# A change to a kernel

A Trainium2 kernel in raw Bass. Each change is traced through the code before it is run; then its result is given, and at the end why.

## The inputs

From the reference program:

~~~python
D_MODEL = 1024
BATCH = 1
SEQ = 512
DEPTH = 2
A_WIDTH = D_MODEL // 2
A_GROUPS = 4
A_GROUP_DIM = A_WIDTH // A_GROUPS
A_CHUNK = 128
HEAD_DIM = 64
B_HEADS = (D_MODEL // 2) // HEAD_DIM
B_KV_HEADS = 2
B_HPG = B_HEADS // B_KV_HEADS
B_WIDTH = B_HEADS * HEAD_DIM
KV_WIDTH = B_KV_HEADS * HEAD_DIM
N_BRANCH = 3
L_CMP = 32
STRIDE_CMP = 16
L_SEL = 64
N_SEL = 16
WINDOW = 256
QBLK = 128
SPLIT_SIZES = (A_WIDTH, A_WIDTH, B_WIDTH, KV_WIDTH, KV_WIDTH, KV_WIDTH, KV_WIDTH, KV_WIDTH, KV_WIDTH, B_HEADS * N_BRANCH)
IN_WIDTH = sum(SPLIT_SIZES)
POOL_WINDOWS = (2, 4, 8, 16)
POOL_GROUPS = 4
POOL_GROUP_DIM = D_MODEL // POOL_GROUPS
N_EXPERT_GROUPS = 4
EXPERTS_PER_GROUP = 8
D_EXPERT = 256
TOP_K_EXPERTS = 2
N_EVEN = (DEPTH + 1) // 2
N_ODD = DEPTH // 2
EPS = 1e-6
NEG_INF = -1e30
FORCE_SCORE = 1e4
kernel_name = 'hybrid_gmlp_nsa_pool_hmoe'
_drawn_inputs = setup_inputs
def setup_inputs(seed: int = 0) -> dict:
    key = jax.random.key(seed)
    keys = iter(jax.random.split(key, 32))
    def nrm(shape, scale):
        return jax.random.normal(next(keys), shape, jnp.float32) * scale
    def gain(shape, noise=0.05):
        return 1.0 + noise * jax.random.normal(next(keys), shape, jnp.float32)
    E, O, L = N_EVEN, N_ODD, DEPTH
    NG, EPG, F = N_EXPERT_GROUPS, EXPERTS_PER_GROUP, D_EXPERT
    return {
        'x': nrm((BATCH, SEQ, D_MODEL), 1.0),
        'mix_norm_even': gain((E, D_MODEL)),
        'w_in': nrm((E, D_MODEL, IN_WIDTH), D_MODEL ** -0.5),
        'a_v_gain': gain((E, A_GROUPS, A_GROUP_DIM)),
        'a_w_s': nrm((E, A_GROUPS, A_CHUNK, A_CHUNK), 0.5 * A_CHUNK ** -0.5),
        'a_b_s': gain((E, A_GROUPS, A_CHUNK), 0.1),
        'q_gain': gain((E, HEAD_DIM)),
        'k_gain': gain((E, N_BRANCH, HEAD_DIM)),
        'cmp_pe': nrm((E, L_CMP, HEAD_DIM), 0.5),
        'w_cmp_k': nrm((E, L_CMP, HEAD_DIM, HEAD_DIM), (L_CMP * HEAD_DIM) ** -0.5),
        'w_cmp_v': nrm((E, L_CMP, HEAD_DIM, HEAD_DIM), (L_CMP * HEAD_DIM) ** -0.5),
        'w_out': nrm((E, D_MODEL, D_MODEL), D_MODEL ** -0.5),
        'mix_norm_odd': gain((O, D_MODEL)),
        'w_pool': nrm((O, POOL_GROUPS, POOL_GROUP_DIM, POOL_GROUP_DIM), POOL_GROUP_DIM ** -0.5),
        'b_pool': nrm((O, POOL_GROUPS, POOL_GROUP_DIM), 0.01),
        'pool_scale': gain((O, D_MODEL), 0.1),
        'ffn_norm': gain((L, D_MODEL)),
        'w_router_group': nrm((L, D_MODEL, NG), D_MODEL ** -0.5),
        'b_router_group': nrm((L, NG), 0.01),
        'w_router_expert': nrm((L, D_MODEL, NG, EPG), D_MODEL ** -0.5),
        'b_router_expert': nrm((L, NG, EPG), 0.01),
        'w_exp_gate': nrm((L, NG, EPG, D_MODEL, F), D_MODEL ** -0.5),
        'w_exp_up': nrm((L, NG, EPG, D_MODEL, F), D_MODEL ** -0.5),
        'w_exp_down': nrm((L, NG, EPG, F, D_MODEL), F ** -0.5),
    }
def setup_inputs(seed=0):
    import zlib
    import numpy as np
    out = dict(_drawn_inputs(seed))
    spreads = {}
    factors = {'a_v_gain': 3.126,
     'k_gain': 3.462,
     'b_pool': 4.148,
     'b_router_group': 3.554,
     'b_router_expert': 2.988}
    for name, (base, spread) in spreads.items():
        noise = np.random.default_rng([zlib.crc32(name.encode()), seed]).standard_normal(out[name].shape)
        drawn = base * np.exp(spread * noise) if base else spread * noise
        out[name] = __import__('jax').numpy.asarray(drawn.astype(out[name].dtype))
    for name, factor in factors.items():
        out[name] = (out[name] * factor).astype(out[name].dtype)
    return out
~~~

## The kernel

This version passes the check below. Parts that the changes do not touch are left out, as marked.

~~~python
import concourse.bass as bass
from concourse import mybir
from contextlib import ExitStack
F32 = mybir.dt.float32
BF16 = mybir.dt.bfloat16
I32 = mybir.dt.int32
ALU = mybir.AluOpType
ACT = mybir.ActivationFunctionType
AX = mybir.AxisListType.X
P = 128
D = 1024
SEQ = 512
NB = SEQ // P
KD = D // P
NEG = -1e30
EPS = 1e-6
HD = 64
NH = 8
LAYERS = 2
# ... lines 20 to 28 left out
def build(nc, t):
    ctx = ExitStack()
    with ctx:
        def sb(name, cols, dt=F32, parts=P):
            return ctx.enter_context(nc.sbuf_tensor(name, [parts, cols], dt))
        def sem(name):
            return ctx.enter_context(nc.semaphore(name))
        def sems(name, n):
            return [sem(f"{name}{i}") for i in range(n)]
        X = sb("x_rows", NB * D)
        NORM = sb("norm", 2 * NB * D)
        TMP = sb("tmp", 6144)
        W0 = sb("w_pair0", 12288)
        W1 = sb("w_pair1", 12288)
        R = sb("rest", 8192)
        ident = sb("ident", P)
# ... lines 45 to 47 left out
        earlier = sb("earlier", P, BF16)
# ... lines 49 to 60 left out
        psum_row = small[:, 64:128]
        coef = small[:, 128:192]
# ... lines 63 to 66 left out
        q_gain = sb("q_gain", 1)
# ... lines 68 to 90 left out
        ps = [ctx.enter_context(nc.psum_tensor(f"ps{i}", [P, 2, 512], F32)) for i in range(4)]
        def bank(i):
            return ps[i // 2][:, i % 2, :]
# ... lines 94 to 97 left out
        xT = NORM[:, 4096:8192].rearrange("p (k t) -> p k t", k=KD)
        YL = NORM[:, :].rearrange("p (k b d) -> p k b d", k=2, b=NB)
        wcmp = NORM[:, 0:4096].rearrange("p (w l e) -> p w l e", w=2, l=32)
        win = [W1[:, i * 4096:(i + 1) * 4096] for i in range(2)]
        kv = W1[:, 8192:11264].rearrange("p (b c) -> p b c", b=NB)
        ws_raw = W1[:, 11264:11776].rearrange("p (g s) -> p g s", g=4)
        wsT = W1[:, 11776:12288].rearrange("p (g t) -> p g t", g=4)
# ... lines 105 to 127 stand in the diff
        hid = TMP[:, 3328:3584]
        hidT = TMP[:, 3584:3840].rearrange("p (j t) -> p j t", j=2)
        ys = [TMP[:, 3840 + s * 1024:4864 + s * 1024] for s in range(2)]
        gu = [w.rearrange("p (a m n) -> p a m n", a=2, m=2) for w in (W0[:, 0:8192], W1[:, 0:8192], NORM[:, :])]
        dn = [w.rearrange("p (a n) -> p a n", a=2) for w in (W0[:, 8192:12288], W1[:, 8192:12288], R[:, 0:4096])]
        w_pool = R[:, 4096:6144].rearrange("p (c e) -> p c e", c=8)
        band = R[:, 6144:6656].rearrange("p (g t) -> p g t", g=4)
        band0 = R[:, 6656:7168].rearrange("p (g t) -> p g t", g=4)
        spill = spill_t[:, :].rearrange("p (g t) -> p g t", g=4)
        pool_b = R[:, 7168:8192]
        pool_sc = R[:, 0:1024]
        gain_v = gains[:, :].rearrange("p (n k) -> p n k", n=4)
        wg_rows = t["w_exp_gate"].rearrange("l g e (p k) f -> (l g e) p (k f)", k=KD)
        wu_rows = t["w_exp_up"].rearrange("l g e (p k) f -> (l g e) p (k f)", k=KD)
# ... lines 142 to 148 stand in the diff
            br, b, _ = un
            return b + 1 - first_key(br, b)
        s_x = sems("x_loaded", NB)
        s_w = sems("win_loaded", len(CH))
# ... lines 153 to 157 left out
        s_wout = sem("wout_loaded")
# ... lines 159 to 165 left out
        s_xs = sems("norm_rows", NB)
# ... lines 167 to 182 left out
        s_mta = sem("mix_evac_act")
# ... lines 184 to 186 left out
        s_cz = sem("cmp_pads")
        s_cm = sem("cmp_done")
# ... lines 189 to 197 left out
        s_cs = sem("cmp_scores")
        s_c1 = sem("cmp_shifted")
        s_c2 = sem("cmp_exp")
# ... lines 201 to 208 stand in the diff
        s_pt = sem("probs_transposed")
# ... lines 210 to 216 stand in the diff
        s_op = sem("out_proj_done")
        s_x1 = sem("mixer_added")
# ... lines 219 to 229 left out
        s_xg = sems("gathered", 2)
        s_xp = sem("slots_transposed")
        s_xe = sem("slotsT_ready")
        s_gul = sems("gate_up_loaded", 3)
        s_dnl = sems("down_loaded", 3)
# ... lines 235 to 240 left out
        s_yr = sem("expert_rows_ready")
        s_yo = sems("expert_rows_stored", 2)
# ... lines 243 to 260 stand in the diff
        s_cb = sem("experts_added")
        s_pt2 = sem("pooled")
# ... lines 263 to 307 left out
        def _(sp):
# ... lines 309 to 317 left out
            def load_win(ch):
                _, c0, n = CH[ch]
                dst = win[ch % 2][:, 0:KD * n].rearrange("p (k n) -> p k n", k=KD)
                src = t["w_in"][0].rearrange("(p k) n -> p k n", k=KD)[:, :, c0:c0 + n]
# ... lines 322 to 340 left out
            sp.dma_start(rb[:, :, 0:4], t["b_router_group"].unsqueeze(0).to_broadcast([P, LAYERS, 4])).then_inc(s_small, 16)
            sp.dma_start(rb[:, :, 4:36], t["b_router_expert"].rearrange("l g e -> l (g e)").unsqueeze(0)
                          .to_broadcast([P, LAYERS, 32])).then_inc(s_small, 16)
            sp.dma_start(v_gain, t["a_v_gain"].rearrange("o g d -> o (g d)").to_broadcast([P, 512])).then_inc(s_small, 16)
            sp.dma_start(kc_gain[:, :], t["k_gain"][0, 0:1, :].to_broadcast([P, HD])).then_inc(s_small, 16)
            with nc.allow_non_contiguous_dma(reason="a few columns of small vectors"):
                for h in range(2):
                    r = slice(HD * h, HD * h + HD)
                    sp.dma_start(q_gain[r, :], t["q_gain"].rearrange("o d -> d o")).then_inc(s_small, 16)
                    sp.dma_start(k_gain[r, :], t["k_gain"][0, 1:3, :].rearrange("r d -> d r")).then_inc(s_small, 16)
                sp.dma_start(b_s[:, :], t["a_b_s"][0].rearrange("g t -> t g")).then_inc(s_small, 16)
                for h in range(2):
                    sp.dma_start(pe[HD * h:HD * h + HD, :], t["cmp_pe"][0].rearrange("l d -> d l")).then_inc(s_small, 16)
# ... lines 354 to 357 left out
            for ch in range(2, len(CH)):
                sp.wait_ge(s_pj, 4 * (ch - 1))
                load_win(ch)
                if ch == 2:
                    sp.wait_ge(s_tp, 2 * NB)
                    for w, name in enumerate(("w_cmp_k", "w_cmp_v")):
                        for g in range(2):
# ... lines 365 to 371 stand in the diff
                    sp.wait_ge(s_op, 2 * NB)
                    load_gate_up(0, 1, (0,))
# ... lines 374 to 396 left out
                if l == 0:
# ... lines 398 to 402 left out
                    sp.dma_start(pool_sc, t["pool_scale"].to_broadcast([P, D])).then_inc(s_poolw, 16)
# ... lines 404 to 407 left out
                with sp.Fori(1, OVER_PAIRS + 1) as j:
                    with sp.If(n_over + 1 > j):
                        for a in range(2):
# ... lines 411 to 422 stand in the diff
                for b in range(NB):
                    for k in range(2):
# ... lines 425 to 434 left out
        def _(pool):
            g = nc.gpsimd
            count = [0]
            def link(ins):
                count[0] += 1
                ins.then_inc(s_gp, 1)
                pool.wait_ge(s_gp, count[0])
# ... lines 442 to 453 left out
            pool.sem_inc(s_const, 1)
# ... lines 455 to 470 left out
            pool.sem_inc(s_const, 1)
            pool.wait_ge(s_hm, 1)
            g.memset(cmp_in[0][:, :, 31:32], 0.0).then_inc(s_cz, 1)
            g.memset(cmp_in[1][:, :, 31:32], 0.0).then_inc(s_cz, 1)
            pool.wait_ge(s_small, SMALL)
# ... lines 476 to 490 stand in the diff
                        out=buf, out_offset=None, in_=norm_dram,
                        in_offset=bass.IndirectOffsetOnAxis(ap=index, axis=0),
# ... lines 493 to 500 left out
                for i in range(2):
                    gather_rows(xg[i], gather_at[:, i:i + 1]).then_inc(s_xg[i], 16)
                for i in range(MAIN + 1):
                    if i + 2 < MAIN:
                        pool.wait_ge(s_xp, pair(l, i))
                        gather_rows(xg[i % 2], gather_at[:, i + 2:i + 3]).then_inc(s_xg[i % 2], 16)
                    if i:
                        pool.wait_ge(s_yr, 2 * pair(l, i - 1))
                        scatter_rows(ys[(i - 1) % 2], scatter_at[:, i - 1:i]).then_inc(s_yo[(i - 1) % 2], 16)
                for k in range(2):
                    pool.wait_ge(s_yo[k], 16 * buffer_fill(l, MAIN - 1))
                pool.sem_inc(s_main, 1)
                n_over = pool.value_load(over_tab[0:1, MAX_OVER:MAX_OVER + 1], min_val=0, max_val=OVER_PAIRS)
                with pool.Fori(1, OVER_PAIRS + 1) as j:
                    with pool.If(n_over + 1 > j):
                        g.tensor_copy(gather_now[:, :], gather_at[:, bass.ds(j + (MAIN - 1), 1)]).then_inc(v_ix[l], 1)
                        g.tensor_copy(scatter_now[:, :], scatter_at[:, bass.ds(j + (MAIN - 1), 1)]).then_inc(v_ix[l], 1)
# ... lines 518 to 524 stand in the diff
                pool.sem_inc(s_all, 1)
            pool.wait_ge(s_x1, 2 * NB)
            for s in range(2):
                g.memset(xg[s], 0.0).then_inc(s_zero, 1)
# ... lines 529 to 545 left out
            pool.sem_inc(s_pool0, 1)
# ... lines 547 to 549 left out
            scale = pool_sc.rearrange("p (g e) -> p g e", g=4)
# ... lines 551 to 559 left out
        def _(act):
            a = nc.scalar
            count = [0]
            def link(ins):
                count[0] += 1
                ins.then_inc(s_av, 1)
                act.wait_ge(s_av, count[0])
            def norm(n):
# ... lines 568 to 574 left out
                for b in (0, 2):
                    a.activation(xs[:, b, :], x3[:, b, :], ACT.Copy,
                                 scale=rstd[:, n * NB + b:n * NB + b + 1]).then_inc(s_xs[b], 1)
            def norm_evac(n):
                for b in range(NB):
                    act.wait_ge(s_tp, 2 * NB * TN[n] + 2 * b + 2)
                    for k in range(4):
                        ins = a.activation(xT[:, 4 + k, b * P:(b + 1) * P],
                                           bank(2 * (b % 2) + 1)[:, k * P:(k + 1) * P], ACT.Copy,
                                           scale=gain_v[:, n, 4 + k:5 + k])
# ... lines 585 to 590 left out
            def proj_tile(ch, b):
                i = 4 * ch + b
                act.wait_ge(s_pj, i + 1)
                src = bank(4 + i % 4)
                if ch == 0:
                    a.activation(q[:, b, :].rearrange("p (i g d) -> p g i d", i=4, g=2),
                                 src.rearrange("p (g i d) -> p g i d", g=2, i=4), ACT.Copy).then_inc(s_pe_, 1)
                elif ch == 1:
                    a.activation(kv[:, b, 0:512], src, ACT.Copy).then_inc(s_pe_, 1)
                elif ch == 2:
                    a.activation(kv[:, b, 512:768], src[:, 0:256], ACT.Copy)
                    a.activation(gate[:, b * 24:(b + 1) * 24], src[:, 256:280], ACT.Exp, scale=-1.0).then_inc(s_pe_, 1)
                elif ch == 3:
                    a.activation(v[:, b, :], src, ACT.Gelu).then_inc(s_pe_, 1)
                else:
                    a.activation(u[:, b, :], src, ACT.Gelu).then_inc(s_pe_, 1)
# ... lines 607 to 612 left out
            a.activation(sq2[:, 0], kv[:, :, 256:384], ACT.Square).then_inc(s_hs, 1)
            a.activation(sq2[:, 1], kv[:, :, 512:640], ACT.Square).then_inc(s_hs, 1)
            act.wait_ge(s_hm, 1)
            a.activation(hstd[:, :], hsq[:, :], ACT.Sqrt).then_inc(s_hd, 1)
            for b in range(NB):
                proj_tile(3, b)
            act.wait_ge(s_pe_, 16)
            a.activation(squares2.rearrange("p (b c) -> p b c", b=NB), v, ACT.Square).then_inc(s_vs, 1)
            act.wait_ge(s_vm, 1)
# ... lines 622 to 631 stand in the diff
            a.activation(csq[0:HD, 1:2], csq[0:HD, 0:1], ACT.Sqrt).then_inc(s_k3, 1)
            q_out(0)
            q_out(1)
            proj_tile(4, 1)
            q_out(2)
            q_out(3)
            proj_tile(4, 2)
# ... lines 639 to 660 stand in the diff
            banks_done = 0
            exps(0)
            exps(1)
            for n, un in enumerate(UNITS):
                nb = key_blocks(un)
                if nb > 2:
                    act.wait_ge(s_pt, banks_done + 2)
                    a.activation(pT[:, n % 2, 2:nb], bank(5)[:, 0:256 * (nb - 2)]
                                 .rearrange("p (a h t) -> p a h t", h=2, t=P), ACT.Copy).then_inc(s_pa, 1)
# ... lines 670 to 676 stand in the diff
                act.wait_ge(s_r1, l + 1)
                a.activation(rt["expo"], rt["exin"], ACT.Exp).then_inc(s_r2, 1)
            def experts(l):
                n = 1 + 2 * l
                def slots_out():
                    for k in range(4):
                        ins = a.activation(xgT[:, k, :], bank(0)[:, k * P:(k + 1) * P], ACT.Copy,
                                           scale=gain_v[:, n, k:k + 1])
                    return ins
                def silu():
                    return a.activation(sg, bank(2)[:, 0:FE], ACT.Silu)
                def hidden_out():
                    return a.activation(hidT, bank(3)[:, 0:2 * P].rearrange("p (j t) -> p j t", j=2), ACT.Copy)
                def rows_out(i):
# ... lines 691 to 693 left out
                    a.activation(ys[i % 2][:, 0:512], bank(4), ACT.Copy).then_inc(s_yr, 1)
                act.wait_ge(s_xp, pair(l, 0))
                slots_out().then_inc(s_xe, 1)
                for i in range(MAIN):
# ... lines 698 to 700 left out
                    silu().then_inc(s_sil, 1)
                    if i + 1 < MAIN:
                        act.wait_ge(s_xp, pair(l, i + 1))
                        slots_out().then_inc(s_xe, 1)
# ... lines 705 to 707 left out
                    hidden_out().then_inc(s_he, 1)
                rows_out(MAIN - 1)
                act.wait_ge(s_main, l + 1)
# ... lines 711 to 724 stand in the diff
            experts(0)
            norm(2)
            for c in range(1, KD, 2):
                act.wait_ge(s_pt2, c + 1)
                a.activation(xT[:, c, :], bank(c), ACT.Copy, scale=gain_v[:, 2, c:c + 1]).then_inc(s_p2a, 1)
# ... lines 730 to 734 left out
        def _(dve):
            ve = nc.vector
            count = [0]
            def link(ins):
                count[0] += 1
                ins.then_inc(s_dv, 1)
                dve.wait_ge(s_dv, count[0])
            def tt(out, in0, in1, op):
                return ve.tensor_tensor(out, in0, in1, op)
            def bc(ap, axis, shape):
                return ap.unsqueeze(axis).to_broadcast(shape)
# ... lines 746 to 776 left out
            for r in range(2):
                c0 = 256 + 256 * r
# ... lines 779 to 783 left out
            dve.wait_ge(s_cz, 2)
            for r in range(2):
                dve.wait_ge(s_mt, 1 + r)
                link(ve.tensor_copy(rawT[:, r, :], bank(r)))
                dve.sem_inc(s_mtv, 1)
                for half in range(2):
                    src = rawT[:, r, 16 * half:16 * half + 496].rearrange("p (n j) -> p j n", j=16)
# ... lines 791 to 795 left out
            ve.tensor_scalar(vsq[:, :], vsq[:, :], 1.0 / P, EPS, ALU.mult, ALU.add).then_inc(s_vm, 1)
            dve.wait_ge(s_vd, 1)
            link(ve.reciprocal(vrstd[:, :], vstd[:, :]))
            for b in range(NB):
                vv = v[:, b, :].rearrange("p (g d) -> p g d", g=4)
                tt(vv, vv, bc(vrstd[:, 4 * b:4 * b + 4], 2, [P, 4, P]), ALU.mult).then_inc(s_vn, 1)
            dve.wait_ge(s_cm, 1)
            ve.tensor_copy(kcn[0:32, 0:HD], bank(2)[0:32, 0:HD])
            link(ve.tensor_copy(kcn[32:64, 0:HD], bank(3)[32:64, 0:HD]))
# ... lines 805 to 814 stand in the diff
            link(ve.reciprocal(csq[0:HD, 2:3], csq[0:HD, 1:2]))
            link(ve.tensor_scalar(kcn[0:HD, 0:HD], kcn[0:HD, 0:HD], csq[0:HD, 2:3], None, ALU.mult))
            link(tt(kcn[0:HD, 0:HD], kcn[0:HD, 0:HD], kc_gain[0:HD, :], ALU.mult))
            ve.tensor_copy(kcn[0:HD, HD:2 * HD], kcn[0:HD, 0:HD]).then_inc(s_kn, 1)
            dve.wait_ge(s_kt, 1)
            ve.tensor_copy(kcT[0:64, :], bank(2)[0:64, 0:32])
            ve.tensor_copy(kcT[64:128, :], bank(2)[64:128, 32:64]).then_inc(s_kv, 1)
            dve.wait_ge(s_mt, 7)
            dve.wait_ge(s_vg, NB)
# ... lines 824 to 834 stand in the diff
            tt(scf, scf, bc(cmax[:, :], 2, [P, NB * NH, 32]), ALU.subtract).then_inc(s_c1, 1)
            dve.wait_ge(s_c2, 1)
            link(ve.tensor_reduce(csum[:, :], scf[:, :, 0:31], AX, ALU.add))
            for b in range(NB):
                ins = tt(sc[:, b], sc[:, b], bc(c_01[:, b], 1, [P, NH, 32]), ALU.mult)
            link(ins)
            link(ve.reciprocal(csum[:, :], csum[:, :]))
            g4 = gate[:, :].rearrange("p (b h r) -> p b h r", b=NB, h=NH)
            link(tt(csum[:, :].rearrange("p (b h) -> p b h", b=NB), csum[:, :].rearrange("p (b h) -> p b h", b=NB),
                    g4[:, :, :, 0], ALU.mult))
            tt(scf, scf, bc(csum[:, :], 2, [P, NB * NH, 32]), ALU.mult).then_inc(s_c3, 1)
            dve.wait_ge(s_c4, 1)
            ve.tensor_copy(pcT[:, 0:4, :], bank(2).rearrange("p (j t) -> p j t", j=4)).then_inc(s_c5, 1)
            dve.wait_ge(s_pe_, 20)
            for gg in range(4):
                dve.wait_ge(s_zd, gg + 1)
                uu = u[:, :, gg * P:(gg + 1) * P]
                ve.scalar_tensor_tensor(uu, bank(4 + gg).rearrange("p (c d) -> p c d", c=NB), b_s[:, gg:gg + 1],
                                        uu, ALU.add, ALU.mult).then_inc(s_ya, 1)
            def maxes(n):
                width = P * key_blocks(UNITS[n])
# ... lines 856 to 887 stand in the diff
                dve.wait_ge(s_op, i + 1)
                dst = x3[:, i // 2, (i % 2) * 512:(i % 2) * 512 + 512]
                tt(dst, dst, bank(i), ALU.add).then_inc(s_x1, 1)
            def route(l):
                lgt = rt["lgt"].rearrange("p (b c) -> p b c", b=NB)
                dve.wait_ge(s_lg, l + 1)
                link(tt(lgt, bank(4)[:, 0:144].rearrange("p (b c) -> p b c", b=NB),
# ... lines 895 to 974 left out
            def experts(l):
                n = 1 + 2 * l
                def slots_out():
                    return tt(xgT[:, 4:8, :], bank(1).rearrange("p (k t) -> p k t", k=4),
                              bc(gain_v[:, n, 4:8], 2, [P, 4, P]), ALU.mult)
                def hidden():
                    return tt(hid, sg, bank(2)[:, FE:2 * FE], ALU.mult)
                def rows_out(i):
# ... lines 983 to 985 left out
                    ve.tensor_copy(ys[i % 2][:, 512:1024], bank(5)).then_inc(s_yr, 1)
                dve.wait_ge(s_xp, pair(l, 0))
                slots_out().then_inc(s_xe, 1)
                for i in range(MAIN):
# ... lines 990 to 992 left out
                    hidden().then_inc(s_h, 1)
                    if i + 1 < MAIN:
                        dve.wait_ge(s_xp, pair(l, i + 1))
                        slots_out().then_inc(s_xe, 1)
# ... lines 997 to 999 left out
                dve.wait_ge(s_main, l + 1)
# ... lines 1001 to 1012 stand in the diff
                                                 ALU.mult, ALU.add))
                    ve.scalar_tensor_tensor(x3[:, b, :], YL[:, 1, b, :], weight[:, 4 + b:5 + b], x3[:, b, :],
                                            ALU.mult, ALU.add).then_inc(s_cb, 1)
# ... lines 1016 to 1020 left out
            for c in range(0, KD, 2):
                dve.wait_ge(s_pt2, c + 1)
                ve.tensor_scalar(xT[:, c, :], bank(c), gain_v[:, 2, c:c + 1], None, ALU.mult).then_inc(s_p2v, 1)
            for b in range(NB):
# ... lines 1025 to 1027 left out
                tt(xb, xb, ps[b][:, :, :], ALU.add).then_inc(s_x3, 1)
# ... lines 1029 to 1033 left out
        def _(pe_):
            te = nc.tensor
            mm = te.matmul
# ... lines 1037 to 1085 left out
            ins.then_inc(s_cm, 1)
# ... lines 1087 to 1094 left out
            te.transpose(bank(2)[:, 0:64], kcn[0:64, :], ident[0:64, 0:64]).then_inc(s_kt, 1)
            pe_.wait_ge(s_mta, 1)
            transpose_blocks(bank(0), q, 2 * P)
            pe_.wait_ge(s_mta, 2)
            transpose_blocks(bank(1), q, 3 * P)
            pe_.wait_ge(s_ws, 16)
            for gg in range(4):
                ins = te.transpose(bank(3)[:, gg * P:(gg + 1) * P], ws_raw[:, gg, :], ident[:, :])
            ins.then_inc(s_mt, 1)
            project(4, 2)
            pe_.wait_ge(s_kv, 1)
            transpose_blocks(bank(2), kv, 256)
# ... lines 1107 to 1196 stand in the diff
                    ins = mm(bank(i), xT[:, k, b * P:(b + 1) * P], wout[:, k, half * 512:(half + 1) * 512],
                             start=(k == 0), stop=(k == KD - 1))
                ins.then_inc(s_op, 1)
            def route(l):
                wr = w_r[:, :].rearrange("p (k c) -> p k c", k=KD)
# ... lines 1202 to 1227 left out
            def experts(l):
                def slots_in(x):
                    xv = x.rearrange("p (c k) -> p k c", k=KD)
                    for k in range(KD):
                        ins = te.transpose(bank(k // 4)[:, (k % 4) * P:(k % 4 + 1) * P], xv[:, k, :], ident[:, :])
                    return ins
                def gate_up(w):
                    for k in range(KD):
                        for a in range(2):
                            ins = mm(bank(2)[64 * a:64 * a + 64, :], xgT[:, k, 64 * a:64 * a + 64],
                                     gu[w][:, a, :, k * FE:(k + 1) * FE], start=(k == 0), stop=(k == KD - 1))
                    return ins
                def hidden_in():
                    hv = hid.rearrange("p (c j) -> p j c", j=2)
                    for jj in range(2):
                        ins = te.transpose(bank(3)[:, jj * P:(jj + 1) * P], hv[:, jj, :], ident[:, :])
                    return ins
                def down(w):
                    for half in range(2):
                        for jj in range(2):
                            for a in range(2):
                                c0 = jj * D + half * 512
                                ins = mm(bank(4 + half)[64 * a:64 * a + 64, :], hidT[:, jj, 64 * a:64 * a + 64],
                                         dn[w][:, a, c0:c0 + 512], start=(jj == 0), stop=(jj == 1))
                    return ins
                def down_pair(i):
# ... lines 1254 to 1257 left out
                    down(SLOTS[l][i % 3]).then_inc(s_y, 1)
                pe_.wait_ge(s_xg[0], 16 * buffer_fill(l, 0))
                slots_in(xg[0]).then_inc(s_xp, 1)
                for i in range(MAIN):
# ... lines 1262 to 1264 left out
                    gate_up(w).then_inc(s_gud, 1)
                    if i + 1 < MAIN:
                        pe_.wait_ge(s_xg[(i + 1) % 2], 16 * buffer_fill(l, i + 1))
                        slots_in(xg[(i + 1) % 2]).then_inc(s_xp, 1)
                    if i:
                        down_pair(i - 1)
# ... lines 1271 to 1293 stand in the diff
            pe_.wait_ge(s_pool0, 1)
            for b in range(NB):
                pe_.wait_ge(s_xs[b], 3)
            for c in range(KD):
# ... lines 1298 to 1336 left out
~~~

## The check

Each version is built for the chip and then run in the instruction-level simulator with its race detector on. The run must end, and the outputs must be finite and agree with the reference within bounds. A version can fail by a data race, a semaphore race, a deadlock, NaN or inf, wrong values, a read of memory that it has not written, or a refusal by the build. The simulator fills memory that was never written with NaN and refuses most reads of bytes that still belong to an earlier tile.

## Change 1, to the kernel above

~~~diff
--- before.py
+++ after.py
@@ -105,23 +105,23 @@
         wout = W1[:, 0:8192].rearrange("p (k n) -> p k n", k=KD)
         u = TMP[:, 0:2048].rearrange("p (b c) -> p b c", b=NB)
         v = TMP[:, 2048:4096].rearrange("p (b c) -> p b c", b=NB)
-        prob = TMP[:, 4096:6144].rearrange("p (u h n) -> p u h n", u=2, h=2)
+        prob = R[:, 0:4096].rearrange("p (u h n) -> p u h n", u=4, h=2)
         squares = TMP[:, 4096:6144]
         cmp_in = [TMP[:, 4096 + 1024 * i:5120 + 1024 * i].rearrange("p (l n) -> p l n", l=32) for i in range(2)]
-        vbd = TMP[:, 4096:4608].rearrange("p (g c) -> p g c", g=2)
+        vc4 = TMP[:, 4096:4224].rearrange("p (g d) -> p g d", g=2)
         kcn = TMP[:, 4608:4736]
         kcsq = TMP[:, 4736:4800]
         kcT = TMP[:, 4864:4896]
+        scT = TMP[:, 4992:6016].rearrange("p (g t) -> p g t", g=2)
         q = R[:, 0:2048].rearrange("p (b c) -> p b c", b=NB)
-        yb = q
-        qT = NORM[:, 0:4096].rearrange("p (g i t) -> p g i t", g=2, i=4)
+        qT = NORM[:, 0:2048].rearrange("p (i t) -> p i t", i=4)
         kT = R[:, 4096:5120].rearrange("p (r t) -> p r t", r=2)
         rawT = R[:, 5120:6144].rearrange("p (r t) -> p r t", r=2)
         v_gain = W1[:, 11776:12288]
         pT = R[:, 6144:8192].rearrange("p (u a h t) -> p u a h t", u=2, a=4, h=2)
         squares2 = R[:, 6144:8192]
         sc = R[:, 6144:7168].rearrange("p (b h n) -> p b h n", b=NB, h=NH)
-        pcT = R[:, 7168:8192].rearrange("p (j t) -> p j t", j=8)
+        pcT = R[:, 5120:6144].rearrange("p (j t) -> p j t", j=8)
         xg = [TMP[:, s * 1024:(s + 1) * 1024] for s in range(2)]
         xgT = TMP[:, 2048:3072].rearrange("p (k t) -> p k t", k=KD)
         sg = TMP[:, 3072:3328]
@@ -142,7 +142,7 @@
         wd_rows = t["w_exp_down"].rearrange("l g e (p j) d -> (l g e) p (j d)", j=2)
         CH = [("q", 1024, 512), ("kc_vc_ks_vs", 1536, 512), ("kw_vw_gates", 2048, 280),
               ("a_v", 512, 512), ("a_u", 0, 512)]
-        UNITS = [(br, b, i) for b in range(NB) for br in range(2) for i in range(4)]
+        UNITS = [(br, b, i) for b in range(NB) for i in range(4) for br in range(2)]
         def first_key(br, b):
             return 0 if br == 0 else max(0, b - 2)
         def key_blocks(un):
@@ -201,8 +201,8 @@
         s_c3 = sem("cmp_prob")
         s_c4 = sem("cmp_prob_transposed")
         s_c5 = sem("cmp_prob_evac")
-        s_c6 = sem("cmp_out")
-        s_c7 = sem("cmp_out_read")
+        s_csr = sem("cmp_scoresT_read")
+        s_cst = sem("cmp_scores_transposed")
         s_qk = sem("scores_done")
         s_mx = sem("row_max_ready")
         s_ex = sem("probs_ready")
@@ -210,7 +210,9 @@
         s_pd = sem("probsT_dve")
         s_pa = sem("probsT_act")
         s_pv = sem("values_done")
-        s_o = sem("values_added")
+        s_cf = sem("coefs_ready")
+        s_sc = sem("probs_scaled")
+        s_ob = sem("values_read")
         s_yt = sem("mixed_transposed")
         s_yv = sem("mixedT_dve")
         s_yc = sem("mixedT_act")
@@ -243,18 +245,12 @@
         s_main = sem("main_pairs_stored")
         v_ix = sems("over_index", LAYERS)
         v_xg = sems("over_gathered", LAYERS)
-        v_xp = sems("over_transposed", LAYERS)
-        v_xe = sems("over_slotsT_ready", LAYERS)
         v_gul = sems("over_gate_up_loaded", LAYERS)
         v_dnl = sems("over_down_loaded", LAYERS)
-        v_gud = sems("over_gate_up_done", LAYERS)
-        v_sil = sems("over_silu_ready", LAYERS)
-        v_h = sems("over_hidden_ready", LAYERS)
-        v_ht = sems("over_hidden_transposed", LAYERS)
-        v_he = sems("over_hiddenT_ready", LAYERS)
-        v_y = sems("over_down_done", LAYERS)
-        v_yr = sems("over_rows_ready", LAYERS)
         v_yo = sems("over_rows_stored", LAYERS)
+        v_pe = sems("over_tensor_steps", LAYERS)
+        v_act = sems("over_scalar_steps", LAYERS)
+        v_dve = sems("over_vector_steps", LAYERS)
         s_zero = sem("gather_buffers_zeroed")
         s_all = sem("experts_done")
         s_yl = sems("expert_out_loaded", NB)
@@ -365,7 +361,10 @@
                             sp.dma_start(wcmp[64 * g:64 * g + 64, w], t[name][0].rearrange("l d e -> d l e"))\
                               .then_inc(s_wcmp, 16)
             sp.wait_ge(s_pj, 20)
-            sp.dma_start(wout, t["w_out"][0].rearrange("(k p) n -> p k n", p=P)).then_inc(s_wout, 16)
+            sp.dma_start(wout[:, 0:4, :], t["w_out"][0, 0:512, :].rearrange("(k p) n -> p k n", p=P)).then_inc(s_wout, 16)
+            for g in range(2):
+                rows = t["w_out"][0, 512 + 256 * g:768 + 256 * g, :]
+                sp.dma_start(wout[HD * g:HD * g + HD, 4:8, :], rows.rearrange("(i d) n -> d i n", d=HD)).then_inc(s_wout, 16)
             for l in range(LAYERS):
                 n = 1 + 2 * l
                 if l == 0:
@@ -411,12 +410,12 @@
                             row = l * NE + sp.value_load(over_tab[0:1, bass.ds(2 * j - 2 + a, 1)],
                                                          min_val=0, max_val=NE - 1)
                             if a == 0:
-                                sp.wait_ge(v_gud[l], j)
+                                sp.wait_ge(v_pe[l], 4 * j - 2)
                             for m, rows in enumerate((wg_rows, wu_rows)):
                                 sp.dma_start(gu[w][:, a, m, :], rows[bass.ds(row, 1)]
                                              .rearrange("a p f -> p (a f)")).then_inc(v_gul[l], 16)
                             if a == 0:
-                                sp.wait_ge(v_y[l], j)
+                                sp.wait_ge(v_pe[l], 4 * j)
                             sp.dma_start(dn[w][:, a, :], wd_rows[bass.ds(row, 1)]
                                          .rearrange("a p f -> p (a f)")).then_inc(v_dnl[l], 16)
                 sp.wait_ge(s_all, l + 1)
@@ -476,15 +475,16 @@
             for b in range(NB):
                 pool.wait_ge(s_vn, b + 1)
                 g.tensor_tensor(v[:, b, :], v[:, b, :], v_gain, ALU.mult).then_inc(s_vg, 1)
-            pool.wait_ge(s_cm, 1)
-            link(g.memset(vbd, 0.0))
-            pool.sem_inc(s_cz, 1)
-            link(g.memset(qT[HD:P, 0], 0.0))
-            link(g.memset(qT[0:HD, 1], 0.0))
-            pool.sem_inc(s_cz, 2)
             pool.wait_ge(s_mtv, 3)
             g.affine_select(out=wsT, in_=wsT, compare_op=ALU.is_ge, fill=0.0, base=0,
                             pattern=[[0, 4], [1, P]], channel_multiplier=-1).then_inc(s_wsm, 1)
+            for n, un in enumerate(UNITS):
+                width = P * key_blocks(un)
+                pool.wait_ge(s_cf, n + 1)
+                for h in range(2):
+                    pr = prob[:, n % 4, h, 0:width]
+                    ins = g.tensor_scalar(pr, pr, coef[:, 2 * n + h:2 * n + h + 1], None, ALU.mult)
+                ins.then_inc(s_sc, 1)
             def experts(l):
                 def gather_rows(buf, index):
                     return pool.indirect_dma_start(
@@ -518,7 +518,8 @@
                         pool.wait_ge(v_ix[l], 2 * j)
                         pool.sem_inc(s_pass, 1)
                         gather_rows(xg[0], gather_now[:, 0:1]).then_inc(v_xg[l], 16)
-                        pool.wait_ge(v_yr[l], 2 * j)
+                        pool.wait_ge(v_act[l], 4 * j)
+                        pool.wait_ge(v_dve[l], 3 * j)
                         pool.sem_inc(s_pass, 1)
                         scatter_rows(ys[0], scatter_now[:, 0:1]).then_inc(v_yo[l], 16)
                         pool.wait_ge(v_yo[l], 16 * j)
@@ -622,10 +623,7 @@
             a.activation(vstd[:, :], vsq[:, :], ACT.Sqrt).then_inc(s_vd, 1)
             def q_out(i):
                 act.wait_ge(s_mt, 3 + i)
-                for g in range(2):
-                    r = slice(HD * g, HD * g + HD)
-                    ins = a.activation(qT[r, g, i, :], bank(i % 2)[r, :], ACT.Copy, scale=q_gain[r, 0:1])
-                ins.then_inc(s_mta, 1)
+                a.activation(qT[:, i, :], bank(i % 2), ACT.Copy, scale=q_gain[:, 0:1]).then_inc(s_mta, 1)
             proj_tile(4, 0)
             act.wait_ge(s_cm, 1)
             act.wait_ge(s_k2, 1)
@@ -639,22 +637,21 @@
             for r in range(2):
                 act.wait_ge(s_mt, 8 + r)
                 a.activation(kT[:, r, :], bank(2 + r), ACT.Copy, scale=k_gain[:, r:r + 1]).then_inc(s_mta, 1)
+            act.wait_ge(s_cs, 1)
+            a.activation(scT[:, 0, :], bank(0), ACT.Copy).then_inc(s_csr, 1)
+            proj_tile(4, 3)
             act.wait_ge(s_c1, 1)
             a.activation(sc, sc, ACT.Exp).then_inc(s_c2, 1)
-            proj_tile(4, 3)
             for j in range(2):
                 act.wait_ge(s_c4, j + 1)
                 if j == 1:
                     a.activation(pcT[:, 4:8, :], bank(3).rearrange("p (j t) -> p j t", j=4), ACT.Copy).then_inc(s_c5, 1)
-            for b in range(NB):
-                act.wait_ge(s_c6, b + 1)
-                a.activation(yb[:, b, :], bank(b), ACT.Copy).then_inc(s_c7, 1)
             def exps(n):
                 br, b, i = UNITS[n]
                 width = P * key_blocks(UNITS[n])
                 act.wait_ge(s_mx, n + 1)
                 for h in range(2):
-                    ins = a.activation(prob[:, n % 2, h, 0:width], bank(2 * (n % 2) + h)[:, 0:width], ACT.Exp,
+                    ins = a.activation(prob[:, n % 4, h, 0:width], bank(2 * (n % 2) + h)[:, 0:width], ACT.Exp,
                                        bias=nmax[:, 2 * n + h:2 * n + h + 1],
                                        accum_out=psum_row[:, 2 * n + h:2 * n + h + 1])
                 ins.then_inc(s_ex, 1)
@@ -670,7 +667,12 @@
                 banks_done += 1 + (nb > 2)
                 if n + 2 < len(UNITS):
                     exps(n + 2)
-            for k in range(1, KD, 2):
+                if n % 8 == 7:
+                    b = un[1]
+                    act.wait_ge(s_pv, n + 1)
+                    a.activation(xT[:, 4:8, b * P:(b + 1) * P], bank(6 + b % 2).rearrange("p (i t) -> p i t", i=4),
+                                 ACT.Copy).then_inc(s_ob, 1)
+            for k in (1, 3):
                 act.wait_ge(s_yt, k + 1)
                 a.activation(xT[:, k, :], bank(k), ACT.Copy).then_inc(s_yc, 1)
             def route(l):
@@ -711,14 +713,14 @@
                 n_over = act.value_load(over_tab[0:1, MAX_OVER:MAX_OVER + 1], min_val=0, max_val=OVER_PAIRS)
                 with act.Fori(1, OVER_PAIRS + 1) as j:
                     with act.If(n_over + 1 > j):
-                        act.wait_ge(v_xp[l], j)
-                        slots_out().then_inc(v_xe[l], 1)
-                        act.wait_ge(v_gud[l], j + 1)
-                        silu().then_inc(v_sil[l], 1)
-                        act.wait_ge(v_ht[l], j)
-                        hidden_out().then_inc(v_he[l], 1)
-                        act.wait_ge(v_y[l], j + 1)
-                        a.activation(ys[0][:, 0:512], bank(4), ACT.Copy).then_inc(v_yr[l], 1)
+                        act.wait_ge(v_pe[l], 4 * j + 1)
+                        slots_out().then_inc(v_act[l], 1)
+                        act.wait_ge(v_pe[l], 4 * j + 2)
+                        silu().then_inc(v_act[l], 1)
+                        act.wait_ge(v_pe[l], 4 * j + 3)
+                        hidden_out().then_inc(v_act[l], 1)
+                        act.wait_ge(v_pe[l], 4 * j + 4)
+                        a.activation(ys[0][:, 0:512], bank(4), ACT.Copy).then_inc(v_act[l], 1)
             norm(1)
             norm_evac(1)
             route(0)
@@ -805,10 +807,9 @@
             link(tt(kcsq[0:HD, :], kcn[0:HD, 0:HD], kcn[0:HD, 0:HD], ALU.mult))
             link(ve.tensor_reduce(csq[0:HD, 0:1], kcsq[0:HD, :], AX, ALU.add))
             ve.tensor_scalar(csq[0:HD, 0:1], csq[0:HD, 0:1], 1.0 / HD, EPS, ALU.mult, ALU.add).then_inc(s_k2, 1)
-            dve.wait_ge(s_cz, 3)
             for gq in range(2):
                 for h in range(4):
-                    ins = ve.tensor_copy(vbd[32 * h:32 * h + 32, gq, HD * h:HD * h + HD],
+                    ins = ve.tensor_copy(vc4[32 * h:32 * h + 32, gq, :],
                                          bank(2 + gq)[64 + 32 * gq:96 + 32 * gq, 0:HD])
             ins.then_inc(s_vb, 1)
             dve.wait_ge(s_k3, 1)
@@ -824,11 +825,12 @@
             ve.tensor_copy(wsT, bank(3).rearrange("p (g t) -> p g t", g=4)).then_inc(s_mtv, 1)
             c_add = cmp_add[:, :].rearrange("p (b n) -> p b n", b=NB)
             c_01 = cmp_01[:, :].rearrange("p (b n) -> p b n", b=NB)
-            dve.wait_ge(s_cs, NB)
+            dve.wait_ge(s_cs, 1)
+            ve.tensor_copy(scT[:, 1, :], bank(1)).then_inc(s_csr, 1)
+            dve.wait_ge(s_cst, 1)
             for b in range(NB):
-                ins = tt(sc[:, b].rearrange("p (g i) n -> p g i n", g=2),
-                         ps[0][:, :, b * P:(b + 1) * P].rearrange("p g (i n) -> p g i n", i=4),
-                         c_add[:, b].unsqueeze(1).unsqueeze(1).to_broadcast([P, 2, 4, 32]), ALU.add)
+                ins = tt(sc[:, b], bank(2 + b // 2)[:, (b % 2) * 256:(b % 2) * 256 + 256].rearrange("p (h n) -> p h n", h=NH),
+                         bc(c_add[:, b], 1, [P, NH, 32]), ALU.add)
             link(ins)
             scf = sc.rearrange("p b h n -> p (b h) n")
             link(ve.tensor_reduce(cmax[:, :], scf, AX, ALU.max))
@@ -856,32 +858,28 @@
                 dve.wait_ge(s_qk, n + 1)
                 ve.tensor_reduce(nmax[:, 2 * n:2 * n + 2], ps[n % 2][:, :, 0:width], AX, ALU.max, negate=True)\
                   .then_inc(s_mx, 1)
+            def coefs(n):
+                br, b, i = UNITS[n]
+                dve.wait_ge(s_ex, n + 1)
+                cf = coef[:, 2 * n:2 * n + 2]
+                link(ve.reciprocal(cf, psum_row[:, 2 * n:2 * n + 2]))
+                tt(cf, cf, g4[:, b, :, 1 + br].rearrange("p (g i) -> p i g", g=2)[:, i, :], ALU.mult).then_inc(s_cf, 1)
             banks_done = 0
             maxes(0)
             maxes(1)
-            dve.wait_ge(s_c7, NB)
+            coefs(0)
             for n, un in enumerate(UNITS):
-                br, b, i = un
                 nb = key_blocks(un)
                 first = min(nb, 2)
+                if n + 1 < len(UNITS):
+                    coefs(n + 1)
                 dve.wait_ge(s_pt, banks_done + 1)
                 banks_done += 1 + (nb > 2)
                 ve.tensor_copy(pT[:, n % 2, 0:first], bank(4)[:, 0:256 * first]
                                .rearrange("p (a h t) -> p a h t", h=2, t=P)).then_inc(s_pd, 1)
                 if n + 2 < len(UNITS):
                     maxes(n + 2)
-                cf = coef[:, 2 * n:2 * n + 2]
-                link(ve.reciprocal(cf, psum_row[:, 2 * n:2 * n + 2]))
-                link(tt(cf, cf, g4[:, b, :, 1 + br].rearrange("p (g i) -> p i g", g=2)[:, i, :], ALU.mult))
-                dve.wait_ge(s_pv, n + 1)
-                for h in range(2):
-                    hh = 4 * h + i
-                    dst = yb[:, b, hh * HD:(hh + 1) * HD]
-                    ins = ve.scalar_tensor_tensor(dst, bank(6 + n % 2)[:, h * HD:(h + 1) * HD],
-                                                  coef[:, 2 * n + h:2 * n + h + 1], dst, ALU.mult, ALU.add)
-                ins.then_inc(s_o, 1)
-                dve.wait_ge(s_o, n + 1)
-            for k in range(0, KD, 2):
+            for k in (0, 2):
                 dve.wait_ge(s_yt, k + 1)
                 ve.tensor_copy(xT[:, k, :], bank(k)).then_inc(s_yv, 1)
             for i in range(2 * NB):
@@ -1001,12 +999,12 @@
                 n_over = dve.value_load(over_tab[0:1, MAX_OVER:MAX_OVER + 1], min_val=0, max_val=OVER_PAIRS)
                 with dve.Fori(1, OVER_PAIRS + 1) as j:
                     with dve.If(n_over + 1 > j):
-                        dve.wait_ge(v_xp[l], j)
-                        slots_out().then_inc(v_xe[l], 1)
-                        dve.wait_ge(v_sil[l], j)
-                        hidden().then_inc(v_h[l], 1)
-                        dve.wait_ge(v_y[l], j + 1)
-                        ve.tensor_copy(ys[0][:, 512:1024], bank(5)).then_inc(v_yr[l], 1)
+                        dve.wait_ge(v_pe[l], 4 * j + 1)
+                        slots_out().then_inc(v_dve[l], 1)
+                        dve.wait_ge(v_act[l], 4 * j - 2)
+                        hidden().then_inc(v_dve[l], 1)
+                        dve.wait_ge(v_pe[l], 4 * j + 4)
+                        ve.tensor_copy(ys[0][:, 512:1024], bank(5)).then_inc(v_dve[l], 1)
                 for b in range(NB):
                     dve.wait_ge(s_yl[b], 32 * (l + 1))
                     link(ve.scalar_tensor_tensor(x3[:, b, :], YL[:, 0, b, :], weight[:, b:b + 1], x3[:, b, :],
@@ -1107,90 +1105,92 @@
             pe_.wait_ge(s_mtv, 3)
             transpose_blocks(bank(3), kv, 512)
             pe_.wait_ge(s_mta, 4)
-            pe_.wait_ge(s_cz, 5)
-            for b in range(NB):
-                for i in range(4):
-                    for g in range(2):
-                        c0 = b * P + i * 32
-                        ins = mm(bank(g)[:, c0:c0 + 32], qT[:, g, i, b * P:(b + 1) * P], kcT[:, :],
-                                 start=True, stop=True)
-                ins.then_inc(s_cs, 1)
+            for i in range(4):
+                for g in range(2):
+                    r = slice(HD * g, HD * g + HD)
+                    ins = mm(bank(g)[32 * i:32 * i + 32, :], kcT[r, :], qT[r, i, :], start=True, stop=True,
+                             tile_position=(HD * g, 32 * i))
+            ins.then_inc(s_cs, 1)
             project(4, 3)
+            pe_.wait_ge(s_csr, 2)
+            pe_.wait_ge(s_mta, 6)
+            for j in range(8):
+                b, g = j // 2, j % 2
+                ins = te.transpose(bank(2 + b // 2)[:, (b % 2) * 256 + g * P:(b % 2) * 256 + (g + 1) * P],
+                                   scT[:, g, b * P:(b + 1) * P], ident[:, :])
+            ins.then_inc(s_cst, 1)
             pe_.wait_ge(s_wsm, 1)
             pe_.wait_ge(s_vg, NB)
             for gg in range(4):
                 pe_.wait_ge(s_pe_, 17 + gg)
                 mm(bank(4 + gg), wsT[:, gg, :], v[:, :, gg * P:(gg + 1) * P], start=True, stop=True).then_inc(s_zd, 1)
             pe_.wait_ge(s_c3, 1)
-            pe_.wait_ge(s_mta, 6)
             for j in range(8):
                 b, g = j // 2, j % 2
                 ins = te.transpose(bank(2 + j // 4)[:, (j % 4) * P:(j % 4 + 1) * P],
                                    sc[:, b, 4 * g:4 * g + 4, :].rearrange("p h n -> p (h n)"), ident[:, :])
                 if j % 4 == 3:
                     ins.then_inc(s_c4, 1)
-            pe_.wait_ge(s_c5, 2)
-            for b in range(NB):
-                for g in range(2):
-                    ins = mm(bank(b)[:, g * 256:(g + 1) * 256], pcT[:, 2 * b + g, :], vbd[:, g, :],
-                             start=True, stop=True)
-                ins.then_inc(s_c6, 1)
             def scores(n):
                 br, b, i = UNITS[n]
                 f = first_key(br, b)
                 nb = key_blocks(UNITS[n])
                 if n >= 2:
                     pe_.wait_ge(s_ex, n - 1)
-                else:
-                    pe_.wait_ge(s_c7, 2 * n + 2)
+                edge = br == 1 and b >= 2
                 for h in range(2):
-                    mm(bank(2 * (n % 2) + h)[:, 0:P * nb], qT[:, h, i, b * P:(b + 1) * P],
-                       kT[:, br, f * P:(b + 1) * P], start=True, stop=False)
+                    r = slice(HD * h, HD * h + HD)
+                    mm(bank(2 * (n % 2) + h)[:, 0:P * nb], qT[r, i, b * P:(b + 1) * P],
+                       kT[r, br, f * P:(b + 1) * P], start=True, stop=False)
                 for h in range(2):
                     o = bank(2 * (n % 2) + h)
-                    edge = br == 1 and b >= 2
                     ins = mm(o[:, P * (nb - 1):P * nb], identb[:, :], mask_causal[:, :], start=False, stop=not edge)
                     if edge:
                         ins = mm(o[:, 0:P], identb[:, :], mask_window[:, :], start=False, stop=True)
                 ins.then_inc(s_qk, 1)
             pe_.wait_ge(s_const, 2)
+            scores(0)
+            pe_.wait_ge(s_c5, 2)
+            scores(1)
             pe_.wait_ge(s_ya, 4)
-            scores(0)
-            scores(1)
             n_act = 0
             for n, un in enumerate(UNITS):
                 br, b, i = un
                 f, nb = first_key(br, b), key_blocks(un)
-                pe_.wait_ge(s_ex, n + 1)
+                pe_.wait_ge(s_sc, n + 1)
                 for a in range(nb):
                     for h in range(2):
                         ins = te.transpose(bank(4 + a // 2)[:, (a % 2) * 256 + h * P:(a % 2) * 256 + (h + 1) * P],
-                                           prob[:, n % 2, h, a * P:(a + 1) * P], ident[:, :])
+                                           prob[:, n % 4, h, a * P:(a + 1) * P], ident[:, :])
                     if a == min(nb, 2) - 1 or (a == nb - 1):
                         ins.then_inc(s_pt, 1)
                 if n + 2 < len(UNITS):
                     scores(n + 2)
                 n_act += nb > 2
+                if br == 0:
+                    if i == 0 and b >= 2:
+                        pe_.wait_ge(s_ob, b - 1)
+                    for h in range(2):
+                        mm(bank(6 + b % 2)[HD * h:HD * h + HD, i * P:(i + 1) * P], vc4[32 * i:32 * i + 32, h, :],
+                           pcT[32 * i:32 * i + 32, 2 * b + h, :], start=True, stop=False,
+                           tile_position=(32 * i, HD * h))
                 pe_.wait_ge(s_pd, n + 1)
                 if nb > 2:
                     pe_.wait_ge(s_pa, n_act)
-                if n >= 2:
-                    pe_.wait_ge(s_o, n - 1)
-                for h in range(2):
-                    for a in range(nb):
+                for a in range(nb):
+                    for h in range(2):
                         vc = 384 + 256 * br + h * HD
-                        ins = mm(bank(6 + n % 2)[:, h * HD:(h + 1) * HD], pT[:, n % 2, a, h, :],
-                                 kv[:, f + a, vc:vc + HD], start=(a == 0), stop=(a == nb - 1))
+                        ins = mm(bank(6 + b % 2)[HD * h:HD * h + HD, i * P:(i + 1) * P], kv[:, f + a, vc:vc + HD],
+                                 pT[:, n % 2, a, h, :], start=False, stop=(br == 1 and a == nb - 1))
                 ins.then_inc(s_pv, 1)
-            pe_.wait_ge(s_o, len(UNITS))
-            for k in range(KD):
-                for b in range(NB):
-                    src = (u if k < 4 else yb)[:, b, (k % 4) * P:(k % 4 + 1) * P]
-                    ins = te.transpose(bank(k)[:, b * P:(b + 1) * P], src, ident[:, :])
+            for k in range(4):
+                for b in range(NB):
+                    ins = te.transpose(bank(k)[:, b * P:(b + 1) * P], u[:, b, k * P:(k + 1) * P], ident[:, :])
                 ins.then_inc(s_yt, 1)
-            pe_.wait_ge(s_wout, 16)
-            pe_.wait_ge(s_yv, 4)
-            pe_.wait_ge(s_yc, 4)
+            pe_.wait_ge(s_ob, NB)
+            pe_.wait_ge(s_wout, 48)
+            pe_.wait_ge(s_yv, 2)
+            pe_.wait_ge(s_yc, 2)
             for i in range(2 * NB):
                 b, half = i // 2, i % 2
                 for k in range(KD):
@@ -1271,23 +1271,23 @@
                     pe_.wait_ge(s_h, pair(l, i))
                     hidden_in().then_inc(s_ht, 1)
                 down_pair(MAIN - 1)
-                pe_.sem_inc(v_gud[l], 1)
-                pe_.sem_inc(v_y[l], 1)
+                pe_.sem_inc(v_pe[l], 4)
                 pe_.wait_ge(s_main, l + 1)
                 n_over = pe_.value_load(over_tab[0:1, MAX_OVER:MAX_OVER + 1], min_val=0, max_val=OVER_PAIRS)
                 w = SLOTS[l][0]
                 with pe_.Fori(1, OVER_PAIRS + 1) as j:
                     with pe_.If(n_over + 1 > j):
                         pe_.wait_ge(v_xg[l], 16 * j)
-                        slots_in(xg[0]).then_inc(v_xp[l], 1)
-                        pe_.wait_ge(v_xe[l], 2 * j)
+                        slots_in(xg[0]).then_inc(v_pe[l], 1)
+                        pe_.wait_ge(v_act[l], 4 * j - 3)
+                        pe_.wait_ge(v_dve[l], 3 * j - 2)
                         pe_.wait_ge(v_gul[l], 64 * j)
-                        gate_up(w).then_inc(v_gud[l], 1)
-                        pe_.wait_ge(v_h[l], j)
-                        hidden_in().then_inc(v_ht[l], 1)
-                        pe_.wait_ge(v_he[l], j)
+                        gate_up(w).then_inc(v_pe[l], 1)
+                        pe_.wait_ge(v_dve[l], 3 * j - 1)
+                        hidden_in().then_inc(v_pe[l], 1)
+                        pe_.wait_ge(v_act[l], 4 * j - 1)
                         pe_.wait_ge(v_dnl[l], 32 * j)
-                        down(w).then_inc(v_y[l], 1)
+                        down(w).then_inc(v_pe[l], 1)
             norm_transpose(1)
             route(0)
             experts(0)
~~~

### Trace

1. Hunks in order.
- Aliases: `prob` moves to `R[:,0:4096]` with four slots. `vbd` becomes `vc4` (TMP 4096:4224), `scT` is new (TMP 4992:6016), `qT` shrinks to NORM 0:2048, `pcT` moves to R 5120:6144, and `yb` goes.
- `UNITS` is reordered to b, i, br.
- Semaphores: `s_c6`, `s_c7`, `s_o` go; `s_csr`, `s_cst`, `s_cf`, `s_sc`, `s_ob` come. Eight `v_*` lists fold into `v_pe`, `v_act`, `v_dve`.
- SP: `wout` arrives in three DMAs; overflow waits are renumbered.
- Pool: memsets and `s_cz` increments are dropped; a scaling loop over units is added; scatter waits are renumbered.
- ACT: `q_out` is one copy, `scT[:,0]` is evacuated, `exps` uses n%4, and `xT[:,4:8]` is evacuated per b.
- DVE: `vc4`, `scT[:,1]`, sums from banks 2 and 3, `coefs`, no value accumulation.
- PE: transposed compressed scores, 64-row scores, transposed values accumulated in banks 6 and 7, fewer final transposes.

2. Memory reuse. Does `prob` hit a live `q`? `exps(0)` waits for `s_mx`, which follows `scores(0)`, issued by PE after all q transposes; matmuls complete in order. Closed. `pcT` covers `rawT`, which DVE consumes for `cmp_in` before `s_cm`; both `pcT` writers wait on `s_c4`, far later. `pcT` no longer lies under `pT` (6144:8192), which matters because it is now read during the unit loop. `vc4` and `scT` lie over `cmp_in`; DVE passes `dve.wait_ge(s_cm, 1)` before `vc4`, and `s_cs` comes after that. `scT` starts at 4992, past `kcT` (end 4896). `qT` covers `wcmp`, and `q_out(0)` follows `act.wait_ge(s_cm, 1)`.

3. Compressed scores. Output `bank(g)[32i:32i+32]` has K=64 rows at 64g and M=32, with `tile_position=(HD * g, 32 * i)`, which agrees with operand starts as the Trainium skill's TensorE page requires. Row tile 0 writes only bank 0 and row tile 64 only bank 1, so two row tiles never share a bank. Banks 0 and 1 were freed by `s_mta` 4. All 128 partitions by 512 columns are written, so `scT` holds no unwritten bytes. `kcT` halves are group 0 and group 1, matching `qT[r]`, whose partitions are (g d).

4. Transposing back. PE waits `s_csr` 2 (one each from ACT and DVE) and `s_mta` 6 (four `q_out`, two `kT`), so banks 2 and 3 are free. Block j lands at bank 2+b//2, column (b%2)*256+g*128, row order 32i+n; DVE reads it as h=4g+i. Correct. Cycle? ACT does `scT`, then `proj_tile(4, 3)`, then `s_c1`; PE runs `project(4, 3)` before waiting `s_csr`. No cycle. The old `s_cz` waits for 3 and 5 go with their increments; `dve.wait_ge(s_cz, 2)` still meets the two memsets.

5. Start of scores. `scores(0)` uses banks 0 and 1, read out by `s_csr`; `scores(1)` uses 2 and 3, guarded by `s_c5` 2. Banks 4 to 7 are guarded by `s_ya` 4 before the loop. Dropping zero padding is sound because both operands are sliced to the same 64 rows. The two halves go to separate banks, and the mask matmul then spans all rows.

6. Coefficients and scaling. `coefs(n)` waits `s_ex` n+1, links the reciprocal, and raises `s_cf` on the product. Pool waits `s_cf` n+1 and scales slot n%4 in SBUF with a [P,1] scalar, which is legal. Only h=1 raises `s_sc`; is h=0 done? The Trainium skill's GPSIMD page says an instruction completes when all cores are done, and each core takes N+1 after its share of N. Both halves are therefore finished. The warning about cross-core reads does not apply: each Pool instruction reads its own partitions and DVE's waited output.

7. Slot reuse, n=0, 1, 14, 31. `exps(n+2)` overwrites the slot of unit n-2. Its `s_mx` n+3 descends from `scores(n+2)`, after the transposes of unit n. Unit 16 reuses slot 0 from unit 12, whose transposes long precede `scores(16)`. Coefficient columns reach 63, the width of `coef`.

8. Removed `s_pv` wait in DVE: can `pT[n%2]` be overwritten while unit n-2 is read? DVE waits for `s_pt` of n; those transposes are issued after the value matmuls of n-1. ACT's half has the same line. Closed. Banks 4 and 5 are rewritten only after `s_pd` n+1 and `s_pa`.

9. Deadlock in the loop. DVE at n=0 needs `s_ex` 2 for `coefs(1)`; ACT runs `exps(0)`, `exps(1)` first, fed by `maxes(0)`, `maxes(1)`. At a middle trip DVE needs `s_ex` n+2, from `exps(n+1)`, issued in ACT's trip n-1. At n=7 ACT issues `exps(9)` and then waits `s_pv` 8; PE needs `s_pd` 8, which DVE gives after `coefs(8)` from `exps(8)`, already issued. At n=16 PE waits `s_ob` 1, raised after unit 7; at n=24, `s_ob` 2, after unit 15. At n=31 neither next-unit call occurs, and `s_ob` reaches 4.

10. PSUM accumulation. Does `start=True` for i=1 wipe i=0 in the same bank? The PSUM page says the flag clears bits, not data, over the bank and written quadrants. The new order finishes br 0 and br 1 of head i before the start for i+1, and no later add touches its columns. h=0 and h=1 use quadrants 0-1 and 2-3. Within a head: compressed start, nb matmuls of br 0, nb of br 1, stop at the last. Right. The K=32 matmuls share one row tile for both h; the following K=128 matmul uses those rows too, so it is not a disjoint row tile running beside them.

11. Output layout. Bank 6+b%2 holds partition 64h+d and column (i,t), copied to `xT[:,4+i]`. `wout[64g+d,4+i]` loads row 512+256g+64i+d. They agree; three DMAs give 48. `xT` overwrite follows the last projection. `vc4[32i:…,h]` and `pcT[32i:…,2b+h]` match by compressed index.

12. End of attention. Final transposes use banks 0 to 3, released by the last `s_sc` through `s_ex`. Output projection waits `s_yv` 2, `s_yc` 2, and `s_ob` 4 for banks 6 and 7. Counts match the loops over (0, 2) and (1, 3).

13. Overflow counters. PE starts at 4, then gives 4j+1 to 4j+4. ACT waits exactly these and gives 4j-3 to 4j; DVE gives 3j-2 to 3j. For j=1: PE waits act 1 and dve 1, dve 2, act 3; DVE waits act 2; Pool waits act 4 and dve 3. SP waits 4j-2 and 4j, the prior gate and down steps. Each semaphore has one engine raising it.

14. The printed lines give no fault. The riskiest new access is the shared value bank, closed by the new `UNITS` order with `pe_.wait_ge(s_ob, b - 1)`. Remaining doubt is the builder's treatment of mixed 64×32 and 32×64 tile positions, on which nothing printed shows a refusal. The forecast is a pass.

Verdict before the run: it passes the check (chance of passing: 77 in 100).

### Result

The version passed the check. It also gave the right result on a Trainium2 chip.

## Why change 1 passed

A near version failed with a data race:

~~~text
PsumBankConflict: PSUM bank conflict (core 0): PE WRITE(ps3) and the earlier Activation READ(ps3) both use PSUM bank 7, partitions 0-31, and nothing orders them: the earlier instruction is Activation instruction #85 and engine PE is only synchronized with Activation instructions through #82.
Prior Instruction I-1341 : ACT Activation wait:S[values_done]>=8 out=[dt.float32@norm_set+6528:[[8192, 128], [512, 4], [1, 128]]] in=[dt.float32@ps3_set+512:[[1024, 128], [1, 512]], 0, 1, 0] func=ActivationFunctionType.Copy  update:S[values_read]++1
[cut]
~~~

From that version to this one:

~~~diff
--- before.py
+++ after.py
@@ -669,4 +669,5 @@
                     exps(n + 2)
                 if n % 8 == 7:
+                    b = un[1]
                     act.wait_ge(s_pv, n + 1)
                     a.activation(xT[:, 4:8, b * P:(b + 1) * P], bank(6 + b % 2).rearrange("p (i t) -> p i t", i=4),
~~~

The easiest place to break was ACT's evacuation of the value banks. Each block `b` accumulates eight units in `bank(6 + b % 2)`. At n = 7, `act.wait_ge(s_pv, n + 1)` is met while PE may go on to unit 8 in bank 7. PE's only wait on `s_ob` in the unit loop, `pe_.wait_ge(s_ob, b - 1)`, starts at `b >= 2`, so ACT must read bank 6 there.

`b = un[1]` ensures this. The following write to bank 6, unit 16, waits for `s_ob` 1; bank 7, read after unit 15, is rewritten at unit 24 after `s_ob` 2.

The near version lacks that line. Its message shows `values_done` >= 8, so n = 7, yet input `ps3_set+512` (bank 7) and output `norm_set+6528`: 4096 + 4·512 + 384, so `b` was 3. That fits the value left by `for b in range(NB):`. PE's writes for block 1 then meet that read unordered; that the writer is unit 8 is likely, since the message does not give its id.

The rule comes from the message and agrees with the Trainium skill's PSUM page: two engines on one bank and quadrant must be ordered.

The trace in hindsight. The forecast was right. Steps 9 to 11 decided it: the alternating banks, the `s_ob` waits at n = 16 and n = 24, and one start per head. They take ACT's `b` as the unit's block; no step quotes `b = un[1]`, the line on which this rests.

Step 1 miscounts: nine `v_*` lists, not eight, fold into `v_pe`, `v_act` and `v_dve` (`v_xp`, `v_xe`, `v_gud`, `v_sil`, `v_h`, `v_ht`, `v_he`, `v_y`, `v_yr`). Step 7 gives 63 as the width of `coef`; 63 is its last column, and its width is 64. Neither slip bears on the forecast.

Step 2's claim that DVE consumes `rawT` before `s_cm` rests partly on left-out lines. The pass settles step 14's doubt about the builder and the mixed tile positions; the separate correct run on a chip shows the result there.

To carry over. When unrolled Python code picks a PSUM bank from a loop variable, check that each engine's function binds it from the current unit, and that the bank read is the one the writer's wait protects.
